# A change to a kernel

A Trainium2 kernel in raw Bass. Each change is traced through the code before it is run; then its result is given, and at the end why.

## The inputs

From the reference program:

~~~python
D_MODEL = 1024
BATCH = 1
SEQ = 1024
DEPTH = 1
GRID_W = 64
CTX_LEN = 256
D_RWKV = 512
D_CONV = 512
RWKV_HEAD = 64
RWKV_HEADS = D_RWKV // RWKV_HEAD
CONV_WIDTH = 3
LORA_W = 64
LORA_A = 64
LORA_G = 128
N_EXPERTS = 16
EC_CAPACITY = 2
D_EXPERT = 1024
NORM_EPS = 1e-6
GN_EPS = 64e-5
RWKV_COLS = 3 * D_RWKV + LORA_W + LORA_A + LORA_G
CONV_COLS = 3 * D_CONV
D_IN = RWKV_COLS + CONV_COLS
HEAD_DIM = 64
A_HEADS = D_MODEL // (2 * HEAD_DIM)
A_KV_HEADS = max(1, A_HEADS // 4)
A_WINDOW = 128
B_HEADS = D_MODEL // (2 * HEAD_DIM)
B_PATTERNS = ((128, 1), (512, 4), (2048, 16))
BLOCK = 128
ROPE_THETA = 10000.0
EPS = 1e-6
NEG = -1e30
A_WIDTH = A_HEADS * HEAD_DIM
A_KV_WIDTH = A_KV_HEADS * HEAD_DIM
B_WIDTH = B_HEADS * HEAD_DIM
MIX_WIDTH = A_WIDTH + B_WIDTH
IN_SPLITS = (A_WIDTH, A_KV_WIDTH, A_KV_WIDTH, A_WIDTH, B_WIDTH, B_WIDTH, B_WIDTH, B_WIDTH)
IN_WIDTH = sum(IN_SPLITS)
_drawn_inputs = setup_inputs
def setup_inputs(seed=0):
    out = dict(first_inputs(seed))
    for name, value in second_inputs(seed + 1).items():
        if name != "x":
            out[name + "_2"] = value
    return out
def setup_inputs(seed=0):
    import zlib
    import numpy as np
    out = dict(_drawn_inputs(seed))
    spreads = {}
    factors = {'c_ctx': 3.86,
     'norm1_g': 5.147,
     'norm2_g': 8.0,
     'w_lora_up': 22.987,
     'a0': 2.817,
     'k_k': 24.163,
     'k_a': 5.674,
     'gn_g': 64.0,
     'gn_b': 64.0,
     'final_g': 2.77,
     'norm_gain_2': 3.054,
     'q_norm_a_2': 8.0,
     'k_norm_a_2': 8.0,
     'sinks_a_2': 200.0,
     'q_norm_b_2': 8.0,
     'k_norm_b_2': 8.0}
    for name, (base, spread) in spreads.items():
        noise = np.random.default_rng([zlib.crc32(name.encode()), seed]).standard_normal(out[name].shape)
        drawn = base * np.exp(spread * noise) if base else spread * noise
        out[name] = __import__('jax').numpy.asarray(drawn.astype(out[name].dtype))
    for name, factor in factors.items():
        out[name] = (out[name] * factor).astype(out[name].dtype)
    return out
~~~

## The kernel

This version passes the check below. Parts that the changes do not touch are left out, as marked.

~~~python
from contextlib import ExitStack
import numpy as np
import concourse.bass as bass
from concourse import mybir
F32 = mybir.dt.float32
F32R = mybir.dt.float32r
U32 = mybir.dt.uint32
ALU = mybir.AluOpType
ACT = mybir.ActivationFunctionType
AX = mybir.AxisListType.X
P = 128
D = 1024
KT = D // P
T = 1024
TT = T // P
# ... lines 16 to 19 left out
C = 64
# ... lines 21 to 23 left out
HP = 4
NRW = 14
NE = 16
CAP = 128
SECOND = 32
# ... lines 29 to 34 left out
def _constants():
# ... lines 36 to 39 left out
    parts = {
        "ident": (p == j),
        "flip": (p + j == P - 1),
        "head": (p // C == j // C),
# ... lines 44 to 100 left out
def sb(nc, ctx, name, shape, dt=F32):
    return ctx.enter_context(nc.sbuf_tensor(name, shape, dt))
class Signals:
    def __init__(self, nc):
        self.nc, self.held = nc, []
    def new(self, name):
        self.held.append(self.nc.alloc_semaphore(name=name))
        return self.held[-1]
    def clear(self):
        self.nc.clear_and_free_semaphores(self.held)
        self.held = []
        self.nc.all_engine_barrier()
def sems(nc, signals, *names):
    return [signals.new(n) for n in names]
def ring_sems(nc, signals, name, n):
    return [signals.new(f"{name}{i}") for i in range(n)]
def phase_project(nc, g, ctx0):
    NB = 4
    NX = TA // P
    WR, SR, RR, MR = 2, 3, 4, 2
# ... lines 121 to 129 stand in the diff
    kept = [(n, j) for n, (kind, j) in enumerate(order) if kind == "rw" and j < 12]
    kept_no = {j: q for q, (n, j) in enumerate(kept)}
    HEADS = [n + 2 for n, (kind, j) in enumerate(order) if kind == "rw" and 4 <= j < 8]
    FIRST = order.index(("rw", 8))
    turns = {FIRST + 2 + j: j for j in range(HP)}
    BLOCKS_OF = (range(0, 4), range(4, 8), range(8, 10))
    with ExitStack() as ctx:
        with ExitStack() as early:
            ada = sb(nc, early, "ada_w_first", [P, NB, KT, 512])
            rest = sb(nc, early, "x_rest", [P, 4, D])
        hTh = sb(nc, ctx, "hT_hi", [P, KT, TA], F32R)
        hTl = sb(nc, ctx, "hT_lo", [P, KT, TA], F32R)
        sq = rest[:, 0, :]
        part = rest[:, 1, :].rearrange("p (r n) -> p r n", r=2)
        three = sb(nc, ctx, "x_rows", [P, 3, D])
        ss = sb(nc, ctx, "x_ss", [P, NX])
        rs = sb(nc, ctx, "x_rs", [P, NX])
        w = sb(nc, ctx, "w_in_ring", [P, WR, KT, P])
# ... lines 148 to 155 left out
        ksq, kn = work[:, RR + MR], work[:, RR + MR + 1]
# ... lines 157 to 160 left out
        xg_all = ksq
# ... lines 162 to 164 left out
        loaded, rows_t, cols, sig_ok, cond_ok = sems(nc, ctx0, "par_loaded", "par_turned", "par_cols", "par_sig", "par_cond")
        ada_in = ring_sems(nc, ctx0, "ada_in", NB)
        parts_ok, part_ok, summed, modded = sems(nc, ctx0, "ada_parts", "ada_part_taken", "ada_summed", "ada_done")
# ... lines 168 to 170 left out
        (sumsq, scaled, turned, put_v, put_a, ready, prod, copied, mixed, ksq_ok, khead, kk_ok, chain_v,
         khread, kcopied, rooted, kroot, h_hi, h_lo, w_hi, w_lo, vturned, vcopied) = sems(nc, ctx0, "pj_sumsq", "pj_scaled", "pj_turned", "pj_put_v", "pj_put_a", "pj_ready", "pj_prod",
# ... lines 173 to 185 left out
        def _(sp):
            def load_w(n):
                kind, j = order[n]
                if n >= WR:
                    sp.wait_ge(w_lo, n - WR + 1)
                at = column(kind, j)
                sp.dma_start(w[:, n % WR, :, :], win[:, :, at:at + P]).then_inc(w_l[n % WR], 16)
            sp.dma_start(g.const[:, :], g.i["consts"]).then_inc(loaded, 16)
            for name, k in ROWS:
                at = ROW_AT[name][0]
                sp.dma_start(prow[at:at + k, :], g.flat(name).rearrange("(r n) -> r n", n=P)).then_inc(loaded, 16)
            at = 0
            for name, k in ROWS2:
                sp.dma_start(prow2[at:at + k, :], g.flat(name).rearrange("(r n) -> r n", n=P)).then_inc(loaded, 16)
                at += k
            for i in range(NX):
                sp.dma_start(xin[i], ctx_v[i] if i < 2 else x_v[i - 2]).then_inc(x_in[i], 16)
            for b in range(NB):
                if b == NB - 1:
                    for n in range(WR):
                        load_w(n)
# ... lines 207 to 212 stand in the diff
            def store_values(j):
                pool.wait_ge(vcopied, 3 * j + 3)
                for a in range(2):
                    pool.dma_start(vt[j, :, :, a], turned_values(j).rearrange("p (i a c) -> p i a c", a=2, c=C)[:, :, a]).then_inc(vstored[j % 2], 16)
            for q, (n, j) in enumerate(kept):
                if n - 1 in turns:
                    store_values(turns[n - 1])
                pool.wait_ge(mixed, n + 1)
                pool.dma_start(scr[j // 4 + 1, j % 4], mix[:, q % MR, :].rearrange("p (c t) -> p c t", t=C)).then_inc(stored[q % MR], 16)
                if 4 <= j < 8:
                    pool.wait_ge(kk_ok, j - 3)
                    pool.dma_start(scr[0, j % 4], kn[:, :].rearrange("p (c t) -> p c t", t=C)).then_inc(stored[2], 16)
            for r in range(MR):
                pool.wait_ge(stored[r], 16 * (len(kept) // MR))
            pool.wait_ge(stored[2], 16 * 4)
            for r in range(2):
                pool.wait_ge(vstored[r], 32 * HP // 2)
        def split_w(act, n):
# ... lines 231 to 237 left out
        def _(act):
            at = sum(k for _, k in ROWS2)
            for n, name in enumerate(("w0", "a0", "k_a")):
# ... lines 241 to 271 left out
            for k in range(KT):
                for lo, hi, j in COLS:
                    last = act.activation(hTh[:, k, lo:hi], xT[:, k, lo:hi], ACT.Identity, scale=a1[:, k, j:j + 1], bias=g.mod[:, k, j:j + 1])
                if k % 2:
                    for lo, hi, j in COLS:
                        last = act.activation(xT[:, k, lo:hi], xT[:, k, lo:hi], ACT.Identity, scale=a1[:, k, j:j + 1], bias=g.mod[:, k, j:j + 1])
# ... lines 278 to 287 left out
            for n in range(NT):
                kind, j = order[n]
                if n - 1 in turns:
                    take_values(turns[n - 1], 2)
                act.wait_ge(prod, n + 1)
                if n >= RR:
                    act.wait_ge(mixed, n - RR + 1)
                a = 3 * (n % 2)
                if kind == "rw":
                    act.activation(raw[:, n % RR, 0:TC], g.ps[a][:, 0:TC], ACT.Copy)
                act.activation(raw[:, n % RR, TC:TC + 512], g.ps[a + 1][:, :], ACT.Copy)
                act.activation(raw[:, n % RR, TC + 512:TA], g.ps[a + 2][:, :], ACT.Copy).then_inc(copied, 1)
                if n + SR < NT:
                    split_w(act, n + SR)
                if n in HEADS:
                    for q, (lo, hi) in enumerate(THIRDS):
                        act.wait_ge(khread, 3 * HEADS.index(n) + q + 1)
                        act.activation(ksq[:, lo:hi], ksq[:, lo:hi], ACT.Sqrt).then_inc(kroot, 1)
# ... lines 306 to 311 stand in the diff
        @block.vector
        def _(dve):
            step = Chain(dve, chain_v)
            def split_lo(n):
                dve.wait_ge(w_hi, n + 1)
                if n == 0:
                    dve.wait_ge(turned, NX)
                dve.tensor_tensor(wl[:, n % SR, :, :], w[:, n % WR, :, :], wh[:, n % SR, :, :], ALU.subtract).then_inc(w_lo, 1)
            dve.memset(g.cond[:, :, :], 0.0).then_inc(cond_ok, 1)
            dve.wait_ge(rows_t, 2)
            dve.tensor_copy(g.pcol[:, :], g.ps[6][:, 0:NROWS]).then_inc(cols, 1)
            dve.tensor_copy(g.pcol2[:, :], g.ps[7][:, 0:48]).then_inc(cols, 1)
            dve.wait_ge(sig_ok, 1)
            dve.wait_ge(cond_ok, 1)
            dve.tensor_tensor(g.cond[:, :, 0:2].rearrange("p k j -> p j k"),
                              g.pcol2[:, 0:16].rearrange("p (j k) -> p j k", j=2),
                              sig[:, :].rearrange("p (j k) -> p j k", j=2), ALU.mult).then_inc(cond_ok, 1)
            dve.wait_ge(cols, 2)
# ... lines 330 to 359 left out
            for k in range(KT):
                dve.wait_ge(h_hi, k + 1)
                if k % 2 == 0:
                    for lo, hi, j in COLS:
                        last = dve.tensor_scalar(xT[:, k, lo:hi], xT[:, k, lo:hi], a1[:, k, j:j + 1], g.mod[:, k, j:j + 1], ALU.mult, ALU.add)
                    step(last)
                dve.tensor_tensor(hTl[:, k, :], xT[:, k, :], hTh[:, k, :], ALU.subtract).then_inc(h_lo, 1)
            for n in range(WR, SR):
                split_lo(n)
            def shift(n, j, dst):
                src = raw[:, n % RR, :]
                step(dve.tensor_scalar(dst, src, g.omu[:, j:j + 1], None, ALU.mult))
                s = src[:, TC:TA].rearrange("p (r c) -> p r c", c=GRID)
                d = dst[:, TC:TA].rearrange("p (r c) -> p r c", c=GRID)
                pairs = [(d[:, :, 1:], s[:, :, :-1]), (d[:, :, :-1], s[:, :, 1:]),
                         (d[:, 1:, :], s[:, :-1, :]), (d[:, :-1, :], s[:, 1:, :]),
                         (dst[:, 1:TC], src[:, 0:TC - 1]), (dst[:, 0:TC - 1], src[:, 1:TC])]
                for i, (o, f) in enumerate(pairs):
                    ins = dve.scalar_tensor_tensor(o, f, g.mus[:, j, i:i + 1], o, ALU.mult, ALU.add)
                    if i < 5:
                        step(ins)
                return ins
            def finish_key(h):
                for q, (lo, hi) in enumerate(THIRDS):
                    dve.wait_ge(khead, 3 * h + q + 1)
                    dve.tensor_scalar(ksq[:, lo:hi], g.ps[6 + q % 2][:, 0:hi - lo], 1e-24, None, ALU.max).then_inc(khread, 1)
                for q, (lo, hi) in enumerate(THIRDS):
                    sl = ksq[:, lo:hi]
                    dve.wait_ge(kroot, 3 * h + q + 1)
                    step(dve.reciprocal(sl, sl))
                    last = dve.tensor_tensor(kn[:, lo:hi], kn[:, lo:hi], sl, ALU.mult)
                last.then_inc(kk_ok, 1)
            for n in range(NT):
                kind, j = order[n]
                if n + SR < NT:
                    split_lo(n + SR)
                if n in HEADS:
                    finish_key(HEADS.index(n))
                if kind == "rw":
                    dve.wait_ge(copied, n + 1)
                    slot = kept_no.get(j, 0) % MR
                    if j < 12 and kept_no[j] >= MR:
                        dve.wait_ge(stored[slot], 16 * (kept_no[j] // MR))
                        if 0 <= kept_no[j] - MR - kept_no[8] < HP:
                            dve.wait_ge(vturned, 3 * (kept_no[j] - MR - kept_no[8]) + 3)
                    dst = mix[:, slot, :] if j < 12 else g.lora[:, :] if j == 12 else xg_all[:, :]
                    shift(n, j, dst).then_inc(mixed, 1)
                    dve.wait_ge(mixed, n + 1)
                if kind == "rw" and 4 <= j < 8:
                    h = j - 4
                    if h >= 1:
                        dve.wait_ge(stored[2], 16 * h)
                    dve.tensor_scalar(kn[:, :], dst, g.p("k_k")[:, h:h + 1], None, ALU.mult).then_inc(ksq_ok, 1)
                    dve.wait_ge(ksq_ok, h + 1)
                elif kind == "rw" and j == 13:
                    dve.tensor_copy(g.xg[:, :], xg_all[:, TC:TA])
                elif kind == "u":
# ... lines 417 to 424 left out
                    dve.tensor_tensor(o, o, rb, ALU.mult).then_inc(mixed, 3)
        @block.tensor
        def _(pe):
# ... lines 428 to 454 left out
                for k in range(KT):
                    mm = pe.transpose(g.ps[2 * (i % 2) + k // 4][:, (k % 4) * P:(k % 4 + 1) * P],
                                      xin[i][:, k * P:(k + 1) * P], g.c("ident"))
                mm.then_inc(turned, 1)
            for b in range(NB + 1):
                if b < NB:
                    modulation(b)
                if b >= 1:
                    add_up(b - 1)
            pe.wait_ge(put_v, NX)
            pe.wait_ge(put_a, NX)
            def turn_values(j, i):
                q = 3 * j + i
                pe.wait_ge(mixed, FIRST + 1 + j)
                if q < 2:
                    pe.wait_ge(khread, 12)
                else:
                    pe.wait_ge(vcopied, q - 1)
# ... lines 473 to 478 stand in the diff
                if n >= 2:
                    pe.wait_ge(copied, n - 1)
                a = 3 * (n % 2)
                parts = ((wl, hTh), (wh, hTl), (wh, hTh))
# ... lines 483 to 488 stand in the diff
                        lhsT = lhs[:, n % SR, k, :]
                        at = dict(start=(k == 0 and p == 0), stop=(k == KT - 1 and p == 2))
                        if kind == "rw":
                            pe.matmul(g.ps[a][:, 0:TC], lhsT, rhs[:, k, 0:TC], **at)
# ... lines 493 to 506 stand in the diff
def phase_wkv(nc, g, ctx0):
    LV = range(1, len(LEVELS))
    LAST = LV[-1]
    NS = NCH
    NH = 2 * HP
    W = HP * C
    names = {
        "pe": ["g0", "g1", "g2", "g3"] + [f"{k}{l}" for l in LV for k in "ztd"] + ["r0", "u", "s"],
        "dve": ["g0", "g1", "g2", "g3"] + [f"w{l}" for l in LV] + ["s"],
        "act": ["e0", "e1", "e2", "e3"] + [f"{k}{l}" for l in LV[:-1] for k in "ty"] + ["a", f"t{LAST}", f"y{LAST}", "r0", "u"],
        "pool": ["key", "end", "b", "ai", "y0a", "y0"],
    }
    def at(engine, s, name):
        return s // 2 * len(names[engine]) + names[engine].index(name) + 1
    def th(s):
        return s // 2 + 1
    def chunk_of(s, d):
        return s if d == 0 else (NCC - 1 - s if s < NCC else NCH - 1 + NCC - s)
    def ny(s):
        return (s - NCC) // 2 + 1 if s >= NCC else 0
    def heads(ap):
        return ap.rearrange("p (h t) -> p h t", t=C)
    def inside(s):
# ... lines 530 to 536 stand in the diff
        group = []
        for q in range(2):
            v = Shared()
            v.chunk = sb(nc, ctx, f"chunk{q}", [P, 3, NH, C])
            v.feat = sb(nc, ctx, f"feat{q}", [P, 6, NH, C])
            v.sw, v.a, v.x, v.gx, v.pi, v.kd = (v.feat[:, i] for i in range(6))
            v.are = [sb(nc, ctx, f"are{q}{i}", [P, NH, 3, C]) for i in range(2)]
            v.end = [sb(nc, ctx, f"end{q}{i}", [P, NH]) for i in range(2)]
            v.bk = sb(nc, ctx, f"bkb{q}", [P, NH, 3, C])
            v.gram = [sb(nc, ctx, f"gram{q}{d}", [P, NH, 3, C]) for d in range(2)]
            v.uv = [sb(nc, ctx, f"uv{q}{d}", [P, NH, C]) for d in range(2)]
            v.sv = [sb(nc, ctx, f"sv{q}{d}", [P, NH, C]) for d in range(2)]
            v.ai, v.y, v.r0 = (sb(nc, ctx, f"{n}{q}", [P, NH, C]) for n in ("ai", "y", "r0"))
            v.t = sb(nc, ctx, f"t{q}", [P, HP, 2, C])
            v.w = sb(nc, ctx, f"w{q}", [P, 2, HP, C])
            v.B = [g.ps[4 * q + i] for i in range(4)]
            v.P, v.Q = v.B[0:2], v.B[2:4]
            group.append(v)
        chunk_in = ring_sems(nc, ctx0, "wk_chunk_in", 2)
        values_in = ring_sems(nc, ctx0, "wk_values_in", 2)
        pe_done = ring_sems(nc, ctx0, "wk_products", 2)
        dve_done = ring_sems(nc, ctx0, "wk_vector", 2)
        act_done = ring_sems(nc, ctx0, "wk_scalar", 2)
        pool_done = ring_sems(nc, ctx0, "wk_pool", 2)
        a_done = ring_sems(nc, ctx0, "wk_a_by_b", 2)
        a_taken = ring_sems(nc, ctx0, "wk_a_by_b_taken", 2)
        lora_done = ring_sems(nc, ctx0, "wk_logits", 2)
        logits_ok = ring_sems(nc, ctx0, "wk_logits_taken", 2)
        tanh_w = ring_sems(nc, ctx0, "wk_tanh_w", 2)
        tanh_a = ring_sems(nc, ctx0, "wk_tanh_a", 2)
        sums_ok = ring_sems(nc, ctx0, "wk_sums", 2)
        exp_done = ring_sems(nc, ctx0, "wk_exp", 2)
        ends_ok = ring_sems(nc, ctx0, "wk_ends", 2)
        ab_ok = ring_sems(nc, ctx0, "wk_features_ab", 2)
# ... lines 571 to 578 stand in the diff
            return ap.unsqueeze(2).to_broadcast([ap.shape[0], ap.shape[1], C])
        @block.sync
        def _(sp):
            def chunk(s):
                for d in range(2):
# ... lines 584 to 592 stand in the diff
                v = group[s % 2]
                if inside(s + 2):
                    sp.wait_ge(r_ok[s % 2], th(s))
                    chunk(s + 2)
                if s >= 2:
                    sp.wait_ge(pe_done[s % 2], at("pe", s - 2, "s"))
                    if ny(s - 2):
                        sp.wait_ge(y_done[s % 2], ny(s - 2))
                for d in range(2):
                    c = chunk_of(s, d)
                    for dst in (v.uv[d], v.sv[d]):
                        sp.dma_start(dst[HALVES[1 - d], :, :], heads(g.vt[c * C:(c + 1) * C, :])).then_inc(values_in[s % 2], 16)
        @block.gpsimd
        def _(pool):
            step = Chain(pool, chain_p)
            for d in range(2):
                ins = pool.memset(group[0].sv[d][HALVES[d], :, :], 0.0)
            ins.then_inc(zeroed, 1)
            pool.wait_ge(zeroed, 1)
            pool.wait_ge(halved, 1)
            eye = g.c("eye").unsqueeze(1)
            def fade(s):
# ... lines 615 to 620 left out
                ins.then_inc(fade_done, 1)
                pool.wait_ge(fade_done, s + 1)
# ... lines 623 to 627 left out
            def a_and_one(s):
                v = group[s % 2]
                pool.wait_ge(a_taken[s % 2], th(s))
                pool.tensor_tensor(v.ai[:, :, :], v.ai[:, :, :], eye.to_broadcast([P, NH, C]), ALU.add).then_inc(pool_done[s % 2], 1)
# ... lines 632 to 640 left out
            def end_block(s):
                v = group[s % 2]
                pool.wait_ge(ends_ok[s % 2], th(s))
                pool.tensor_tensor(v.are[s // 2 % 2][:, :, 2], eye.to_broadcast([P, NH, C]),
                                   over_tokens(v.end[s // 2 % 2][:, :]), ALU.mult).then_inc(pool_done[s % 2], 1)
                pool.wait_ge(pool_done[s % 2], at("pool", s, "end"))
            def first_inverse(s, name):
                v, lo = group[s % 2], 0 if name == "y0a" else HP
                pool.wait_ge(dve_done[s % 2], at("dve", s, "g1" if name == "y0a" else "g3"))
                for d in range(2):
                    ins = pool.tensor_tensor(v.y[HALVES[d], lo:lo + HP], v.gram[d][HALVES[d], lo:lo + HP, 0],
                                             eye[HALVES[d]].to_broadcast([C, HP, C]), ALU.add)
                ins.then_inc(pool_done[s % 2], 1)
                pool.wait_ge(pool_done[s % 2], at("pool", s, name))
            for h in TURNS:
                if inside(h - 1):
                    fade(h - 1)
                if inside(h + 1):
                    second_b(h + 1)
                    a_and_one(h + 1)
                if inside(h + 2):
                    key(h + 2)
                    end_block(h + 2)
                if inside(h + 1):
                    first_inverse(h + 1, "y0a")
# ... lines 666 to 672 stand in the diff
                act.wait_ge(pe_done[s % 2], at("pe", s, f"t{l}"))
                act.activation(v.t[:, :, :, :].rearrange("p j d t -> p (j d t)"), v.Q[0][:, :], ACT.Copy).then_inc(act_done[s % 2], 1)
            def inverse(s, l):
                v = group[s % 2]
                act.wait_ge(pe_done[s % 2], at("pe", s, f"d{l}"))
                for i in range(2):
                    ins = act.activation(v.y[:, i::2, :], heads(v.Q[i][:, 0:W]), ACT.Copy)
                ins.then_inc(act_done[s % 2], 1)
            def end_columns(s, p):
                v = group[s % 2]
                act.wait_ge(dve_done[s % 2], at("dve", s, f"g{p}"))
                banks = v.P if p % 2 else v.Q
                for d in range(2):
                    ins = act.activation(v.gram[d][:, 2 * p:2 * p + 2, 2],
                                         banks[d][:, 0:6 * C].rearrange("p (h a t) -> p h a t", h=2, a=3)[:, :, 2], ACT.Copy)
                ins.then_inc(act_done[s % 2], 1)
            def take_r0(s):
                v = group[s % 2]
# ... lines 691 to 704 left out
            def decay_rate(s):
                v = group[s % 2]
                act.wait_ge(logits_ok[s % 2], th(s))
                step(act.activation(v.sw, v.sw, ACT.Tanh, scale=0.5))
                act.activation(v.sw, v.sw, ACT.Identity, bias=g.c("one")).then_inc(tanh_w[s % 2], 1)
            def learning_rate(s):
                v = group[s % 2]
                act.activation(v.a, v.a, ACT.Tanh, scale=0.5).then_inc(tanh_a[s % 2], 1)
# ... lines 713 to 761 left out
        def _(dve):
# ... lines 763 to 766 left out
            def mark(ins):
                chain.n += 1
                ins.then_inc(chain_v, 1)
# ... lines 770 to 786 left out
            def a_by_b(s):
                v = group[s % 2]
                dve.wait_ge(a_done[s % 2], th(s))
                dve.tensor_tensor(v.ai[:, :, :], heads(v.B[3][:, :]), g.c("turn").unsqueeze(1).to_broadcast([P, NH, C]),
                                  ALU.mult).then_inc(a_taken[s % 2], 1)
            def new_state(s):
                v, n = group[s % 2], group[(s + 1) % 2]
                dve.wait_ge(pe_done[s % 2], at("pe", s, "s"))
                dve.wait_ge(fade_done, s + 1)
# ... lines 796 to 808 left out
            def logits(s):
                v = group[s % 2]
                dve.wait_ge(lora_done[s % 2], th(s))
                for kind, dst in enumerate((v.sw, v.a)):
                    ins = dve.tensor_tensor(dst, heads(v.Q[kind][:, :]), over_tokens(g.unit(kind)), ALU.add)
                ins.then_inc(logits_ok[s % 2], 1)
            def sums(s):
# ... lines 816 to 818 left out
                dve.wait_ge(chain_v, n)
                dve.tensor_tensor(v.x[0:C], v.pi[0:C], v.sw[0:C], ALU.subtract)
                n = mark(dve.tensor_tensor(v.x[C:P], over_tokens(v.pi[C:P, :, C - 1]), v.pi[C:P], ALU.subtract))
                dve.wait_ge(chain_v, n)
# ... lines 823 to 843 left out
            def feature_b(s):
                v = group[s % 2]
                dve.wait_ge(chain_v, sw_no[s])
                dve.scalar_tensor_tensor(v.bk[:, :, 0], v.chunk[:, 0], -0.5, v.sw, ALU.mult, ALU.mult).then_inc(ab_ok[s % 2], 1)
            mark(dve.tensor_scalar(ka[:, :], g.unit(2), 0.5, None, ALU.mult))
            dve.tensor_scalar(oka[:, :], g.unit(2), -0.5, 1.0, ALU.mult, ALU.add).then_inc(halved, 1)
            dve.wait_ge(zeroed, 1)
            dve.wait_ge(halved, 1)
# ... lines 852 to 891 left out
        def _(pe):
            def r0(s):
# ... lines 894 to 898 left out
                for n in range(NH):
# ... lines 900 to 902 left out
            def solve(s):
                v = group[s % 2]
                pe.wait_ge(act_done[s % 2], at("act", s, "r0"))
                for n in range(NH):
# ... lines 907 to 909 left out
            def carry(s):
                v = group[s % 2]
                pe.wait_ge(act_done[s % 2], at("act", s, "u"))
                for n in range(NH):
# ... lines 914 to 916 left out
            def outputs(s):
                v = group[s % 2]
                places = [(HP * half + j, HALVES[half], slice(j * C, (j + 1) * C)) for j in range(HP) for half in range(2)]
                for i, (n, rows, cols) in enumerate(places):
                    for d in range(2):
                        pe.matmul(v.B[d][rows, cols], v.sv[d][HALVES[d], n], v.are[s // 2 % 2][HALVES[d], n, 1], start=(i < 2), stop=False)
                for i, (n, rows, cols) in enumerate(places):
                    for d in range(2):
                        mm = pe.matmul(v.B[d][rows, cols], v.uv[d][:, n], v.gram[d][:, n, 1], start=False, stop=(i >= NH - 2))
                mm.then_inc(y_done[s % 2], 1)
            def products(s):
                v = group[s % 2]
                pe.wait_ge(ab_ok[s % 2], th(s))
                for n in range(NH):
# ... lines 931 to 954 left out
            def logits(s):
                v = group[s % 2]
                if s >= 2:
                    pe.wait_ge(dve_done[s % 2], at("dve", s - 2, "g2"))
                    pe.wait_ge(act_done[s % 2], at("act", s - 2, "e2"))
                for half in range(2):
                    for j in range(HP):
                        n, c0 = HP * half + j, (2 * j + half) * C
                        for d in range(2):
                            c = chunk_of(s, d) * C
                            for k in range(2):
                                mm = pe.matmul(v.Q[k][HALVES[d], n * C:(n + 1) * C], up[HALVES[k], d, c0:c0 + C], g.lora[HALVES[k], c:c + C],
# ... lines 967 to 978 left out
                            mm = pe.matmul(v.P[d][HALVES[par], j * C:(j + 1) * C], v.ai[HALVES[d], 2 * j + par], v.y[HALVES[d], 2 * j + par],
                                           start=True, stop=True)
                mm.then_inc(pe_done[s % 2], 1)
            def turned(s, l):
                v = group[s % 2]
                if l == 1 and inside(s + 2):
                    pe.wait_ge(logits_ok[s % 2], th(s + 2))
                for j in range(HP):
                    mm = pe.transpose(v.Q[0][:, j * P:(j + 1) * P], v.y[:, 2 * j:2 * j + 2].rearrange("p j t -> p (j t)"), g.c("ident"))
                mm.then_inc(pe_done[s % 2], 1)
            def join(s, l):
                v = group[s % 2]
                pe.wait_ge(act_done[s % 2], at("act", s, f"t{l}"))
                pe.wait_ge(dve_done[s % 2], at("dve", s, f"w{l}"))
                for j in range(HP):
                    for d in range(2):
                        for par in range(2):
# ... lines 996 to 1003 stand in the diff
                    z(h, 1)
                    turned(h, 1)
                if inside(h - 1):
                    r0(h - 1)
                if inside(h):
                    join(h, 1)
                if inside(h - 1):
                    solve(h - 1)
                if inside(h + 1):
                    products(h + 1)
                if inside(h):
                    z(h, 2)
                    turned(h, 2)
                if inside(h - 1):
                    carry(h - 1)
                if inside(h):
                    join(h, 2)
                if inside(h - 1) and h - 1 >= NCC:
# ... lines 1022 to 1047 left out
def phase_heads_out(nc, g, ctx0, blocks):
# ... lines 1049 to 1056 left out
    for q, kind in enumerate(kinds):
        seq[kind, seen.get(kind, 0)] = q
        seen[kind] = seen.get(kind, 0) + 1
    with ExitStack() as ctx:
        up = sb(nc, ctx, "lora_up2", [P, HP * P])
# ... lines 1062 to 1074 left out
        multiplied, taken_part, summed, taken, row_in = sems(
            nc, ctx0, "ada_multiplied", "ada_part_taken2", "ada_summed2", "ada_taken_second", "ada_row_in")
        adaw = g.i["ada_w"].rearrange("l (k p) n -> p (l k) n", p=P)
        loaded, chain_v = sems(nc, ctx0, "ho_loaded", "ho_chain")
# ... lines 1079 to 1081 left out
        lora_ok, xg_ok, picked, a_read, kk_ok, squared, inverted, raised, rks_ok, shifted = sems(
# ... lines 1083 to 1099 left out
        def _(sp):
# ... lines 1101 to 1109 left out
            for d in range(2):
                sp.dma_start(up[C * d:C * d + C, :], g.i["a_lora_up"][0, d]).then_inc(loaded, 16)
# ... lines 1112 to 1115 left out
            for dst, at in ((g.g1, 2 * D), (g.g2, 5 * D)):
# ... lines 1117 to 1125 left out
        def _(pe):
# ... lines 1127 to 1152 left out
            def rates(i):
# ... lines 1154 to 1156 left out
                for d in range(2):
                    half = slice(C * d, C * d + C)
                    pe.matmul(g.ps[bank(f"a{d}", i)][:, :], up[half, hp * P:(hp + 1) * P],
                              g.lora[half, TC + q * HALF:TC + (q + 1) * HALF], start=True, stop=True).then_inc(done["a"], 1)
# ... lines 1161 to 1164 left out
            def spread(i):
# ... lines 1166 to 1169 left out
                pe.matmul(into("bonus", i)[:, :], g.c("head"), tok(rks, i), start=True, stop=True).then_inc(done["bonus"], 1)
            for i in range(NP_):
                pe.matmul(into("mean", i)[:, :], g.c("head"), tok(g.yT, i), start=True, stop=True).then_inc(done["mean"], 1)
            pe.wait_ge(picked, HP + 3)
            into("var", 0)
            for i, (hp, q) in enumerate(pieces):
# ... lines 1176 to 1202 left out
        def _(act):
# ... lines 1204 to 1229 left out
            act.activation(g.lora[0:C, TC:TA], g.lora[C:P, TC:TA], ACT.Copy).then_inc(lora_ok, 1)
# ... lines 1231 to 1253 left out
        def _(dve):
            step = Chain(dve, chain_v)
# ... lines 1256 to 1266 left out
            def take(b):
                dve.wait_ge(summed, b + 1)
                if blocks[b] in ROWS_OF:
                    dst = (g.g1 if blocks[b] < 6 else g.g2)[:, ROWS_OF[blocks[b]] * 512:(ROWS_OF[blocks[b]] + 1) * 512]
# ... lines 1271 to 1287 left out
            for hp in range(HP):
                dve.tensor_copy(pick[:, hp, 2 * hp:2 * hp + 2], g.c("head")[:, 0:P:C]).then_inc(picked, 1)
# ... lines 1290 to 1320 left out
def phase_mix_out(nc, g, ctx0):
    with ExitStack() as ctx:
# ... lines 1323 to 1334 left out
        rw = sb(nc, ctx, "router", [P, KT, NE])
        aff = sb(nc, ctx, "aff", [P, TT, NE])
        mx = sb(nc, ctx, "aff_max", [P, TT])
        w_hi, w_lo, m_hi, m_lo, rw_in, chain_v, chain_a = sems(
# ... lines 1339 to 1342 left out
        prod, x1_ok, sumsq, xn_ok, turned, h2_ok, logit, ex_ok, shifted, aff_ok, aff_t = sems(
# ... lines 1344 to 1355 left out
        def _(sp):
            sp.dma_start(rw[:, :, :], g.i["router_w"].rearrange("l (k p) n -> p (l k) n", p=P)).then_inc(rw_in, 16)
# ... lines 1358 to 1379 left out
        def _(pe):
# ... lines 1381 to 1387 left out
            def route(t):
# ... lines 1389 to 1391 left out
                for k in range(KT):
                    mm = pe.matmul(g.ps[6][:, t * NE:(t + 6) * NE], h2[:, t % 2, k, :],
                                   rw[:, k, :].unsqueeze(1).to_broadcast([P, 6, NE]), start=(k == 0), stop=(k == KT - 1))
                mm.then_inc(logit, 1)
            for t in range(TT):
# ... lines 1397 to 1399 left out
                for k in range(KT):
                    if t == 0:
                        pe.wait_ge(w_lo, k + 1)
                    for p, (lhs, rhs) in enumerate(((ml, wh), (mh, wl), (mh, wh))):
# ... lines 1404 to 1415 left out
            for t in range(TT):
                lo, rows = (t, NE) if t < TT // 2 else (t - 2, SECOND + NE)
                mm = pe.transpose(g.ps[t // 4][0:rows, (t % 4) * P:(t % 4 + 1) * P],
                                  aff[:, lo:t + 1, :].rearrange("p t e -> p (t e)"), g.c("ident"))
            mm.then_inc(aff_t, 1)
        @block.scalar
        def _(act):
# ... lines 1423 to 1433 left out
            for t in range(TT):
                act.wait_ge(x1_ok, t + 1)
                act.activation(sq[:, :], x1[:, t % 2, :], ACT.Square, accum_out=ss[:, t:t + 1]).then_inc(chain_a, 1)
                act.wait_ge(chain_a, t + 1)
# ... lines 1438 to 1450 left out
        def _(dve):
            step = Chain(dve, chain_v)
# ... lines 1453 to 1487 left out
def phase_experts(nc, g, ctx0):
# ... lines 1489 to 1492 left out
    for e in range(NE):
        loads += [(kind, e, h) for kind in ("gate", "up") for h in range(PARTS)]
# ... lines 1495 to 1497 left out
    place = {x: n for n, x in enumerate(loads)}
    with ExitStack() as ctx:
# ... lines 1500 to 1519 left out
        (w_read, hi_ok, lo_ok, xs_t, xs_put, xs_hi, xs_ok, sig, gs, hid_ok, hid_t, hid_hi, hidT_ok, o_ok, added, top, top_t, later, flipped, picked, chain_v) = sems(
# ... lines 1521 to 1526 left out
        src = {"gate": g.i["exp_w_gate"], "up": g.i["exp_w_up"], "down": g.i["exp_w_down"]}
        tasks = {}
        for e in range(NE):
            tasks[after("gate", e)] = ("gate", e)
            tasks[after("up", e)] = ("up", e)
            tasks[after("down", e)] = ("down", e)
        @block.sync
        def _(sp):
            for n, (kind, e, h) in enumerate(loads):
# ... lines 1536 to 1560 left out
        def _(pe):
# ... lines 1562 to 1577 left out
            def product(kind, e, bank, lhs_hi, lhs_lo):
                for h in range(PARTS):
                    n = place[kind, e, h]
                    pe.wait_ge(lo_ok, n + 1)
                    for k in range(PART):
                        kk = h * PART + k
                        for p, (lhs, wide) in enumerate(((lhs_lo, wh[:, n % RH]), (lhs_hi, wl[:, n % RH]), (lhs_hi, wh[:, n % RH]))):
# ... lines 1585 to 1596 left out
            for e in range(NE + 1):
                if e < NE:
# ... lines 1599 to 1602 left out
                    product("up", e, 4, xsh, xsl)
# ... lines 1604 to 1614 left out
        def _(act):
# ... lines 1616 to 1633 left out
            for n in range(1, len(loads) + 1):
# ... lines 1635 to 1641 left out
                if kind == "up" and e + 1 < NE:
                    put_xs(e + 1)
                turned = 0 if (kind, e) == ("up", 0) else e + 1 if kind == "down" and e + 1 < NE else -1
# ... lines 1645 to 1652 left out
        def _(dve):
            step = Chain(dve, chain_v)
# ... lines 1655 to 1679 left out
            value, index = g.ps[6][:, 0:NE], g.ps[6][:, NE:2 * NE]
            dve.tensor_tensor(taken[:, :], halves[:, 0, 0], value, ALU.is_ge)
            step(dve.scalar_tensor_tensor(offset[:, :], halves[:, 0, 1], -float(T // 2), index, ALU.add, ALU.subtract))
            dve.tensor_tensor(g.valsT[:, :], halves[:, 0, 0], value, ALU.max)
            step(dve.tensor_tensor(offset[:, :], offset[:, :], taken[:, :], ALU.mult))
            step(dve.scalar_tensor_tensor(offset[:, :], index, float(T // 2), offset[:, :], ALU.add, ALU.add))
# ... lines 1686 to 1688 left out
            for n in range(1, len(loads) + 1):
# ... lines 1690 to 1697 left out
                if kind == "up":
# ... lines 1699 to 1706 left out
                if kind == "down":
# ... lines 1708 to 1710 left out
                    for q in range(2):
                        s = slice(q * 512, (q + 1) * 512)
                        last = dve.scalar_tensor_tensor(o[:, e % 2, s], g.ps[6 + q][:, :], g.valsT[:, e:e + 1], g.g2[:, s], ALU.mult, ALU.mult)
                    last.then_inc(o_ok, 1)
                turned = 0 if (kind, e) == ("up", 0) else e + 1 if kind == "down" and e + 1 < NE else -1
# ... lines 1716 to 1722 left out
def phase_second_project(nc, g, ctx0):
# ... lines 1724 to 1730 left out
    with ExitStack() as ctx:
# ... lines 1732 to 1757 left out
        rows_in, h_out, rooted, ok, rooted2, scaled, turned, h_hi, h_lo, chain_a = sems(
# ... lines 1759 to 1761 left out
        w_hi, w_lo, released = sems(nc, ctx0, "sp_w_hi", "sp_w_lo", "sp_w_read")
        (tab_in, gain_in, prod, squared, hroot, hsum, taken, rot, rturned, rput, chain_v, sig_ok) = sems(
# ... lines 1764 to 1772 left out
        rot_no = {x: i for i, x in enumerate(rots)}
        gates = [(n, t) for n, t in tiles if BLOCKS[n][2] in ("ga", "gb")]
        gate_no = {x: i for i, x in enumerate(gates)}
# ... lines 1776 to 1786 left out
        def _(sp):
            sp.dma_start(x[0], x_v[0]).then_inc(x_in[0], 16)
            for q, (blk, k) in enumerate(pieces):
# ... lines 1790 to 1795 left out
                if q == WR - 1:
                    sp.dma_start(rope[:, :, :, :], g.i["rope"].rearrange("p (t q c) -> p t q c", t=TT, q=4)).then_inc(tab_in, 16)
                    for i, name in enumerate(("q_norm_a_2", "k_norm_a_2", "q_norm_b_2", "k_norm_b_2")):
                        sp.dma_start(gains[:, i, :], g.i[name].to_broadcast([P, HD])).then_inc(gain_in, 16)
        @block.gpsimd
        def _(pool):
# ... lines 1802 to 1817 left out
            for q, (blk, k) in enumerate(pieces):
# ... lines 1819 to 1837 left out
        def _(pe):
# ... lines 1839 to 1856 left out
            for m, (n, t) in enumerate(tiles):
# ... lines 1858 to 1866 left out
                for k in range(KT):
# ... lines 1868 to 1870 left out
                    for p, (lhs, rhs) in enumerate(((hTl, wh), (hTh, wl), (hTh, wh))):
# ... lines 1872 to 1885 left out
        def _(act):
# ... lines 1887 to 1890 left out
            def store_gate(i):
                n, t = gates[i]
                act.wait_ge(taken, tiles.index((n, t)) + 1)
# ... lines 1894 to 1896 left out
            def root(t, j):
# ... lines 1898 to 1900 left out
                act.activation(xn[t % 2], x[t % HT], ACT.Square, accum_out=ss[:, j, t:t + 1]).then_inc(chain_a, 1)
                root.n += 1
                act.wait_ge(chain_a, root.n)
# ... lines 1904 to 1931 left out
            for m, (n, t) in enumerate(tiles):
# ... lines 1933 to 1966 left out
        def _(dve):
            step = Chain(dve, chain_v)
# ... lines 1969 to 1976 left out
            def low(t):
                dve.wait_ge(h_hi, t + 1)
                for i in range(2):
                    hi, lo = (h[:, 4 * i:4 * i + 4, :] for h in parts_of(t))
                    last = dve.tensor_tensor(lo, g.ps[6 + i][:, :].rearrange("p (k t) -> p k t", t=P), hi, ALU.subtract)
# ... lines 1982 to 1994 left out
            for m, (n, t) in enumerate(tiles):
# ... lines 1996 to 2048 left out
def phase_second_attend(nc, g, ctx0):
    pairs = [(0, hp, t) for hp in range(AH // 2) for t in range(TT)] + [(1, hp, t) for t in range(TT) for hp in range(BH // 2)]
    NPAIR = len(pairs)
    with ExitStack() as ctx:
# ... lines 2053 to 2061 left out
        (loaded, sunk, qk, part, maxed, exped, pturned, pcopied_v, pcopied_a, pv, chain_v, out_ok, normed) = sems(
# ... lines 2063 to 2066 left out
        def keys(i):
            b, hp, t = pairs[i // 2]
            lo = 0 if b else max(0, t - 1)
            return lo, t + 1 - lo
# ... lines 2071 to 2089 left out
        def _(pe):
            def score(p):
                b, hp, t = pairs[p]
                lo, n = keys(2 * p)
                if p >= 1:
                    pe.wait_ge(maxed, 2 * p)
                for j, (c0, c1) in enumerate(parts(2 * p)):
                    for side in range(2):
# ... lines 2098 to 2100 left out
                        mm = pe.matmul(g.ps[2 * side + j][:, 0:c1 - c0], q, k[:, lo * P + c0:lo * P + c1], start=True, stop=True)
                mm.then_inc(qk, 1)
            def turn(i):
                lo, n = keys(i)
# ... lines 2105 to 2111 left out
            def value(p):
                b, hp, t = pairs[p]
                lo, n = keys(2 * p)
# ... lines 2115 to 2118 left out
                for j in range(n):
                    for side in range(2):
                        h = 2 * hp + side
                        v = g.vb[:, lo + j, h * HD:(h + 1) * HD] if b else g.va[:, lo + j, h // (AH // AKV) * HD:(h // (AH // AKV) + 1) * HD]
# ... lines 2123 to 2135 left out
        def _(act):
# ... lines 2137 to 2146 left out
            def copy(i):
# ... lines 2148 to 2151 left out
                lo = 0 if c == n else c
                if lo < 4:
                    act.activation(pT[:, i % 4, lo:min(n, 4), :].rearrange("p k t -> p (k t)"), g.ps[4][:, lo * P:min(n, 4) * P], ACT.Copy).then_inc(pcopied_a, 1)
# ... lines 2155 to 2163 left out
        def _(dve):
            step = Chain(dve, chain_v)
# ... lines 2166 to 2170 left out
            def soft(i):
                b, hp, t = pairs[i // 2]
                lo, n = keys(i)
# ... lines 2174 to 2182 left out
                for j, (c0, c1) in enumerate(cuts):
# ... lines 2184 to 2222 left out
def phase_second_out(nc, g, ctx0):
    with ExitStack() as ctx:
# ... lines 2225 to 2232 left out
        w_hi, w_lo, m_hi, m_lo, prod, ok = sems(
# ... lines 2234 to 2255 left out
        def _(pe):
            for t in range(TT):
# ... lines 2258 to 2260 left out
                for k in range(KT):
                    if t == 0:
                        pe.wait_ge(w_lo, k + 1)
                    for p, (lhs, rhs) in enumerate(((ml, wh), (mh, wl), (mh, wh))):
# ... lines 2265 to 2301 left out
def phase_second(nc, g, signals):
    with ExitStack() as ctx:
        g.mixT = sb(nc, ctx, "mixT", [P, KT, T])
        with ExitStack() as heads:
# ... lines 2306 to 2315 left out
            phase_second_project(nc, g, signals)
            g.wraw2 = sb(nc, heads, "w_out2_raw", [P, 3, D])
            g.w_out2_in = ring_sems(nc, signals, "so_w_in", 3)
            phase_second_attend(nc, g, signals)
        phase_second_out(nc, g, signals)
def build(nc, args, out):
# ... lines 2322 to 2340 left out
    with ExitStack() as ctx:
        g.ps = [ctx.enter_context(nc.psum_tensor(f"bank{b}", [P, 512], F32)) for b in range(8)]
# ... lines 2343 to 2347 left out
        g.a2 = sb(nc, ctx, "a2", [P, KT])
        g.valsT = sb(nc, ctx, "valsT", [P, NE])
        g.idxT = sb(nc, ctx, "idxT", [P, NE], U32)
        g.omu = sb(nc, ctx, "omu", [P, NRW])
        g.mus = sb(nc, ctx, "mus", [P, NRW, 6])
        def c(name):
            at, n = CONST_AT[name]
            return g.const[:, at:at + n]
        def p(name):
            at, n = ROW_AT[name]
            return g.pcol[:, at:at + n]
        def unit(n):
            return g.pcol2[:, 24 + 8 * n:32 + 8 * n]
        g.c, g.p, g.unit = c, p, unit
        lasting = Signals(nc)
        g.gates_out = ring_sems(nc, lasting, "gates_stored", 2)
        g.out_done = ring_sems(nc, lasting, "out_done", 3)
        signals = Signals(nc)
# ... lines 2366 to 2371 stand in the diff
                g.xg = sb(nc, mid, "xg", [P, T])
                phase_project(nc, g, signals)
                g.yT = sb(nc, mid, "yT", [P, HP, T])
                phase_wkv(nc, g, signals)
                signals.clear()
                g.g1 = sb(nc, mid, "g1_row", [P, D])
                g.wraw = sb(nc, mid, "w_out_raw", [P, 3, D])
                g.w_out_in = ring_sems(nc, signals, "mo_w_in", 3)
                phase_heads_out(nc, g, signals, range(4, 12))
                phase_mix_out(nc, g, signals)
            signals.clear()
            phase_experts(nc, g, signals)
        signals.clear()
        phase_second(nc, g, signals)
_INS = ['x', 'c', 'ctx', 'c_ctx', 'ada_w', 'ada_b', 'norm1_g', 'norm2_g', 'w_in', 'shift_mu', 'w0', 'w_lora_up', 'a0',
        'a_lora_up', 'k_k', 'k_a', 'r_k', 'g_lora_up', 'gn_g', 'gn_b', 'conv_w', 'w_out', 'router_w', 'exp_w_gate',
        'exp_w_up', 'exp_w_down', 'final_g', 'norm_gain_2', 'w_in_2', 'q_norm_a_2', 'k_norm_a_2', 'sinks_a_2',
        'q_norm_b_2', 'k_norm_b_2', 'w_out_2']
# ... lines 2390 to 2405 left out
~~~

## The check

Each version is built for the chip and then run in the instruction-level simulator with its race detector on. The run must end, and the outputs must be finite and agree with the reference within bounds. A version can fail by a data race, a semaphore race, a deadlock, NaN or inf, wrong values, a read of memory that it has not written, or a refusal by the build. The simulator fills memory that was never written with NaN and refuses most reads of bytes that still belong to an earlier tile.

## Change 1, to the kernel above

~~~diff
--- before.py
+++ after.py
@@ -121,9 +121,10 @@
     THIRDS = ((0, 512), (512, 1024), (1024, TA))
     order = []
     order.append(("rw", 0))
-    for i in range(4):
+    for i in range(3):
         order += [("rw", 4 + i), ("b", i), ("c", i), ("u", i)]
-    order += [("rw", j) for j in (8, 9, 10, 11, 1, 2, 3, 13, 12)]
+    order += [("rw", j) for j in (7, 8, 9, 10, 11, 1, 2, 3, 12, 13)]
+    order += [("b", 3), ("c", 3), ("u", 3)]
     def column(kind, j):
         return j * P if kind == "rw" else NRW * P + "bcu".index(kind) * 512 + j * P
     NT = len(order)
@@ -207,6 +208,9 @@
                 sp.dma_start(ada[:, b, :, :], adaw[:, :, b * 512:(b + 1) * 512]).then_inc(ada_in[b], 16)
             for n in range(WR, NT):
                 load_w(n)
+            for d in range(2):
+                sp.dma_start(g.lora_up[0:64, d, :], g.i["w_lora_up"][0, d]).then_inc(g.up_in, 16)
+                sp.dma_start(g.lora_up[64:128, d, :], g.i["a_lora_up"][0, d]).then_inc(g.up_in, 16)
         @block.gpsimd
         def _(pool):
             vt = g.vt.rearrange("(i p) (a j c) -> j p i a c", p=P, a=2, j=HP)
@@ -306,6 +310,9 @@
                 if n in turns:
                     take_values(turns[n], 0)
                     take_values(turns[n], 1)
+                if n - 2 == order.index(("rw", 12)):
+                    act.wait_ge(mixed, n - 1)
+                    act.activation(g.lora[0:64, :], g.lora[0:64, :], ACT.Tanh)
                 if kind == "rw" and 4 <= j < 8:
                     act.wait_ge(ksq_ok, j - 3)
                     act.activation(ksq[:, :], kn[:, :], ACT.Square).then_inc(kcopied, 1)
@@ -473,6 +480,14 @@
                 for m, b in enumerate(BLOCKS_OF[i]):
                     mm = pe.transpose(g.ps[6 + q % 2][:, m * P:(m + 1) * P], mix[:, kept_no[8 + j] % MR, b * P:(b + 1) * P], g.c("ident"))
                 mm.then_inc(vturned, 1)
+            def key_sums(h, thirds):
+                pe.wait_ge(kcopied, h + 1)
+                for q in thirds:
+                    lo, hi = THIRDS[q]
+                    if 3 * h + q >= 2:
+                        pe.wait_ge(khread, 3 * h + q - 1)
+                    pe.matmul(g.ps[6 + q % 2][:, 0:hi - lo], g.c("head"), ksq[:, lo:hi],
+                              start=True, stop=True).then_inc(khead, 1)
             for n in range(NT):
                 kind, j = order[n]
                 pe.wait_ge(w_lo, n + 1)
@@ -483,6 +498,8 @@
                 for k in range(KT):
                     if n == 0:
                         pe.wait_ge(h_lo, k + 1)
+                    if n in HEADS and k in (2, 6):
+                        key_sums(HEADS.index(n), (0, 1) if k == 2 else (2,))
                     if k == KT // 2 and n - 1 in turns:
                         turn_values(turns[n - 1], 2)
                     for p, (lhs, rhs) in enumerate(parts):
@@ -493,14 +510,6 @@
                         pe.matmul(g.ps[a + 1][:, :], lhsT, rhs[:, k, TC:TC + 512], **at)
                         mm = pe.matmul(g.ps[a + 2][:, :], lhsT, rhs[:, k, TC + 512:TA], **at)
                 mm.then_inc(prod, 1)
-                if n in HEADS:
-                    h = HEADS.index(n)
-                    pe.wait_ge(kcopied, h + 1)
-                    for q, (lo, hi) in enumerate(THIRDS):
-                        if 3 * h + q >= 2:
-                            pe.wait_ge(khread, 3 * h + q - 1)
-                        pe.matmul(g.ps[6 + q % 2][:, 0:hi - lo], g.c("head"), ksq[:, lo:hi],
-                                  start=True, stop=True).then_inc(khead, 1)
                 if n in turns:
                     turn_values(turns[n], 0)
                     turn_values(turns[n], 1)
@@ -530,7 +539,7 @@
         return 0 <= s < NS
     HALVES = (slice(0, C), slice(C, P))
     with ExitStack() as ctx:
-        up = sb(nc, ctx, "lora_up", [P, 2, NH * C])
+        up = g.lora_up
         ka = sb(nc, ctx, "half_k_a", [P, NH])
         oka = sb(nc, ctx, "one_less_half_k_a", [P, NH])
         faded = sb(nc, ctx, "faded", [P, NH, C])
@@ -571,8 +580,8 @@
         r_ok = ring_sems(nc, ctx0, "wk_features_r", 2)
         y_done = ring_sems(nc, ctx0, "wk_y", 2)
         y_taken = ring_sems(nc, ctx0, "wk_y_taken", 2)
-        up_in, zeroed, tanh_ok, halved, fade_done, chain_v, chain_a, chain_p = sems(
-            nc, ctx0, "wk_up_in", "wk_zeroed", "wk_lora_tanh", "wk_halved", "wk_faded", "wk_chain", "wk_chain_a", "wk_chain_p")
+        zeroed, halved, fade_done, chain_v, chain_a, chain_p = sems(
+            nc, ctx0, "wk_zeroed", "wk_halved", "wk_faded", "wk_chain", "wk_chain_a", "wk_chain_p")
         block = ctx.enter_context(nc.Block())
         TURNS = range(-3, NS + 1)
         def over_tokens(ap):
@@ -584,9 +593,6 @@
                     for half in range(2):
                         sp.dma_start(group[s % 2].chunk[HALVES[d], :, HP * half:HP * half + HP, :],
                                      g.rkv[chunk_of(s, d), HALVES[half], 0:3]).then_inc(chunk_in[s % 2], 16)
-            for d in range(2):
-                sp.dma_start(up[0:64, d, :], g.i["w_lora_up"][0, d]).then_inc(up_in, 16)
-                sp.dma_start(up[64:128, d, :], g.i["a_lora_up"][0, d]).then_inc(up_in, 16)
             chunk(0)
             chunk(1)
             for s in range(NS):
@@ -666,7 +672,6 @@
                     first_inverse(h + 1, "y0")
         @block.scalar
         def _(act):
-            act.activation(g.lora[0:64, :], g.lora[0:64, :], ACT.Tanh).then_inc(tanh_ok, 1)
             step = Chain(act, chain_a)
             def turned(s, l):
                 v = group[s % 2]
@@ -996,8 +1001,7 @@
                             mm = pe.matmul(v.Q[par][HALVES[d], j * C:(j + 1) * C], v.t[HALVES[par], j, d], v.w[HALVES[par], d, j],
                                            start=True, stop=True)
                 mm.then_inc(pe_done[s % 2], 1)
-            pe.wait_ge(up_in, 64)
-            pe.wait_ge(tanh_ok, 1)
+            pe.wait_ge(g.up_in, 64)
             pe.wait_ge(zeroed, 1)
             for h in TURNS:
                 if inside(h):
@@ -2366,6 +2370,8 @@
         with ExitStack() as first:
             g.g2 = sb(nc, first, "g2_row", [P, D])
             g.affT = sb(nc, first, "affT", [SECOND + NE, T // 2])
+            g.lora_up = g.g2[:, :].rearrange("p (d n) -> p d n", d=2)
+            (g.up_in,) = sems(nc, signals, "wk_up_in")
             with ExitStack() as mid:
                 g.bT = sb(nc, mid, "bT", [P, 4, T])
                 g.lora = sb(nc, mid, "lora", [P, TA])
~~~

### Trace

1. The diff, hunk by hunk.
 - `order`: three groups instead of four, then rw 7, 8, 9, 10, 11, 1, 2, 3, 12, 13, then b3, c3, u3. `HEADS`, `FIRST`, `turns` and `kept` follow from it.
 - Sync queue: four DMAs into `g.lora_up`, each adding 16 to `g.up_in`.
 - ACT loop: a `Tanh` on `g.lora[0:64, :]` two tiles after rw 12, behind `mixed`.
 - PE: new `key_sums`, banks 6 and 7, semaphores `kcopied`, `khread`, `khead`.
 - PE loop: `key_sums` called at k = 2 (thirds 0, 1) and k = 6 (third 2), inside the weight tile's loop.
 - PE loop: the old block after `mm.then_inc(prod, 1)` is removed, with its waits on `kcopied` and `khread`.
 - phase_wkv: `up` becomes `g.lora_up`; `up_in` and `tanh_ok` go, with their DMAs, Tanh and waits; PE waits on `g.up_in` for 64.
 - build: `g.lora_up` is a view of `g.g2`; `g.up_in` is allocated from `signals`.

2. The new order by number. rw0 is 0; rw4, b0, c0, u0 are 1 to 4; rw5 is 5, rw6 is 9, rw7 is 13. rw8 to rw11 are 14 to 17, rw1 to rw3 are 18 to 20, rw12 is 21, rw13 is 22, and b3, c3, u3 are 23 to 25. NT stays 26. `HEADS` is n + 2 for each key tile: [3, 7, 11, 15]. `FIRST` is 14 and `turns` is {16: 0, 17: 1, 18: 2, 19: 3}. The `kept` sequence (0, 4, 5, 6, 7, 8, ..., 11, 1, 2, 3) is unchanged, so the `mix` slots are too.

3. Do key sums and value turns collide in banks 6 and 7, now that head 3 sits at n = 15 and the first turn at n = 16? `turn_values` carries `pe.wait_ge(khread, 12)` for q < 2, and 12 reads means all four heads' thirds have been read. The wait separates them. The tile products use banks `3 * (n % 2)` to +2, so 0 to 5: no accumulation group shares a bank with the key sums placed in its middle.

4. Is `xg_all`, which is `ksq`, overwritten too early? rw13 is n = 22, written by DVE after `finish_key(3)` at n = 15 on the same engine, whose waits on `kroot` cover the ACT writes. DVE takes no later input from the heads' `ksq`.

5. Now `key_sums` at its first use, n = 3, h = 0. At k = 2, `pe.wait_ge(kcopied, 1)`: ACT increments it in its iteration 1, after `act.wait_ge(ksq_ok, 1)`. DVE sets `ksq_ok` in iteration 1 after `copied` 2. PE has already finished tiles 0 to 2, so this resolves. Thirds 0 and 1 have 3h + q = 0 and 1, below 2, so no `khread` wait. They issue, and `khead` rises to 2.

6. At k = 6, third 2: 3h + q = 2, so `pe.wait_ge(khread, 1)`. Who raises `khread` to 1? Only `finish_key(0)` on DVE, through `dve.tensor_scalar(ksq[:, lo:hi], g.ps[6 + q % 2]...).then_inc(khread, 1)`. DVE calls it in its iteration n = 3. What stands ahead of it there?

7. In that iteration the lines run in this order: `if n + SR < NT: split_lo(n + SR)`, then `if n in HEADS: finish_key(...)`. SR is 3, so `split_lo(6)` comes first, and it begins with `dve.wait_ge(w_hi, 7)`.

8. Who raises `w_hi` to 7? ACT, by `split_w(act, n + SR)` in its iteration n = 3, which is `split_w(6)`. That stands after `act.wait_ge(prod, n + 1)`, so after `prod` 4, and after the copies out of banks 3 to 5. The body of `split_w` and its calls ahead of the loop are left out. The printed waits still fix the count: `split_lo(n)` waits for n + 1, the ring `wh` is indexed `n % SR`, and the loop begins at tile SR, so tile 6 is the seventh split.

9. `prod` 4 comes from `mm.then_inc(prod, 1)` after the whole k loop of PE's tile 3. PE is inside that loop, at k = 6, waiting on `khread` 1. The cycle is: PE tile 3 (khread 1) → DVE iteration 3, `split_lo(6)` (w_hi 7) → ACT iteration 3 (prod 4) → PE tile 3.

10. Could any stream step past its wait? Each of these waits stands in its engine's own instruction stream ahead of the later work. The DVE reads that would free PE come later in DVE's stream, and PE's remaining matmuls of k = 6 and 7 come after its wait. The Trainium skill's PSUM page says matmuls start and complete in program order, and its TensorE page limits reordering to pulling LDWEIGHTS ahead; neither moves `prod` before the wait. The count is not met from an earlier head either, as h = 0 is the first.

11. Did the removed block have this cycle? It stood after `mm.then_inc(prod, 1)`, so ACT could pass `prod` 4 and split tile 6, and DVE could then reach `finish_key`. Only the third matmul of the head waits on this head's own read. Calling it ahead of `prod` is what closes the loop.

12. The remaining places, briefly. The Tanh runs at ACT n = 23 after `mixed` 22, which DVE reaches with rw12 (n = 21), so the `g.lora` rows are written. It covers partitions 0 to 63, as the removed line did. `g.lora_up` is 2 × 512 columns of 128 partitions, exactly the [P, 1024] of `g2`; the four DMAs give 64, which PE awaits. The printed use of `g2` as a gate row begins in phase_heads_out, after `signals.clear()`. The printed lines leave nothing open here.

13. Weighing. The aliasing of `g2` and the moved Tanh are ordered. The split of the key sums closes a three-engine wait cycle at tile 3, on every schedule, before any output exists. The forecast is a deadlock in phase_project.

Verdict before the run: it deadlocks (chance of passing: 3 in 100).

### Result

The version deadlocked.

~~~text
DeadlockException: Deadlock detected!
simulate(): machine quiescent with 47 timeline(s) still parked — deadlock:
  core 0 I-142: parked on SemWait { wait: SyncWait { sync_type: semaphore, id: 145, ant_name: Some("pj_kk"), wait_mode: sem_ge_imm, wait_value: Some(1), wait_reg: None }, receive_overhead_ns: 8 }
  core 0 I-1492: parked on SemWait { wait: SyncWait { sync_type: semaphore, id: 147, ant_name: Some("pj_khread"), wait_mode: sem_ge_imm, wait_value: Some(1), wait_reg: None }, receive_overhead_ns: 29 }
  core 0 I-327: parked on SemWait { wait: SyncWait { sync_type: semaphore, id: 140, ant_name: Some("pj_prod"), wait_mode: sem_ge_imm, wait_value: Some(4), wait_reg: None }, receive_overhead_ns: 8 }
~~~

## Trying a fix

Step 9 found this cycle. I-1492 is PE awaiting `pj_khread` 1 at k = 6; I-327 is ACT awaiting `pj_prod` 4. DVE sits in `split_lo(6)` at `w_hi` 7, likely behind the cut; I-142, `pj_kk` 1, is Pool's `kk_ok` wait. DVE must read third 0 before `split_lo(6)`.

~~~diff
--- before.py
+++ after.py
@@ -399,8 +399,8 @@
             for n in range(NT):
                 kind, j = order[n]
+                if n in HEADS:
+                    finish_key(HEADS.index(n))
                 if n + SR < NT:
                     split_lo(n + SR)
-                if n in HEADS:
-                    finish_key(HEADS.index(n))
                 if kind == "rw":
                     dve.wait_ge(copied, n + 1)
~~~

At tiles 3, 7, 11 and 15 DVE now reads the thirds before its split, so PE finishes the tile. `kroot` then needs ACT's split of tile n + 3, whose load needs `w_lo` n + 2; DVE has already given n + 3, so no new cycle appears. The weight buffers keep their `w_hi` wait. The left-out body of `split_w` and storage of `turned_values` are the remaining risks, the latter because head 3 now stands close to the first turn. Chance of passing: 80 in 100.

The patched version passed the check.

The run confirms that the swap ends the stall with the key sums still inside the k loop; the patched version was not run on a chip. The patch cures the fault. `split_lo(n + SR)` now also follows the `kroot` waits. It never overlapped this head's roots, since each root waits for a `khread` that DVE used to raise only after that split.

"DVE must read third 0 before `split_lo(6)`" holds only while third 2 stays ahead of `prod`; issuing it after `prod` is another place to mend, which was not run.

## Why change 1 failed

The deciding rule comes from the code: each engine issues its own waits in order, so a wait may not stand ahead of an increment on which its own release depends. A chip would hang too (not run), as the semaphore values are the same; the Trainium skill's page on debugging hangs lists unsatisfiable semaphore waits among the causes. The earlier kernel was protected because its sums stood after `mm.then_inc(prod, 1)`.

The trace in hindsight. One detail of step 8 is false: tile 3 is ("c", 0), not an "rw" tile, so ACT copies only banks 4 and 5 there, not bank 3. The wait cycle does not rest on it. Steps 6, 7 and 9 decided it and hold. Step 8 leans on the left-out body of `split_w`, and said so; its count follows from `split_lo`, `% SR` and the loop's start, and the stall agrees with it. The aliasing of `g2` and the moved Tanh, left as ordered in step 12, agree with the patched version, which keeps both. The trace named no second fault, and the run showed none.

To carry over. When a wait on another engine's result is moved ahead of an increment it used to follow, walk that other engine's stream up to the awaited increment, and check that no wait standing before it depends on the increment now delayed.
